# A change to a kernel

A Trainium2 kernel in raw Bass. Each change is traced through the code before it is run; then its result is given, and at the end why.

## The inputs

From the reference program:

~~~python
D_MODEL = 1024
BATCH = 1
SEQ = 256
DEPTH = 2
GRID_W = 64
CTX_LEN = 256
RET_HEADS = 4
RET_QK_HEAD = 128
RET_V_HEAD = 256
RET_QK_WIDTH = RET_HEADS * RET_QK_HEAD
RET_V_WIDTH = RET_HEADS * RET_V_HEAD
CONV_WIDTH = 1024
CONV_TAPS = 3
D_FF = 2816
CHUNK = 128
N_MOD = 9
ROPE_BASE = 10000.0
NORM_EPS = 1e-6
IN_SECTIONS = (RET_QK_WIDTH, RET_V_WIDTH, RET_QK_WIDTH, RET_V_WIDTH, CONV_WIDTH, CONV_WIDTH, CONV_WIDTH, D_MODEL, D_MODEL)
IN_WIDTH = 2 * RET_QK_WIDTH + 2 * RET_V_WIDTH + 3 * CONV_WIDTH + 2 * D_MODEL
KV_WIDTH = RET_QK_WIDTH + RET_V_WIDTH
kernel_name = "hybrid_retention_shortconv_macaron_dit"
_drawn_inputs = setup_inputs
def setup_inputs(seed: int = 0) -> dict:
    key = jax.random.key(seed)
    ks = jax.random.split(key, 20)
    def nrm(k, shape, scale=1.0):
        return jax.random.normal(k, shape, jnp.float32) * scale
    base_decay = jnp.log1p(-jnp.power(2.0, -5.0 - jnp.arange(RET_HEADS, dtype=jnp.float32)))
    return {
        "x": nrm(ks[0], (BATCH, SEQ, D_MODEL)),
        "c": nrm(ks[1], (BATCH, D_MODEL)),
        "ctx": nrm(ks[2], (BATCH, CTX_LEN, D_MODEL)),
        "c_ctx": nrm(ks[3], (D_MODEL,)),
        "norm_w": 1.0 + nrm(ks[4], (DEPTH, 3, D_MODEL), 0.05),
        "w_mod": nrm(ks[5], (DEPTH, D_MODEL, N_MOD * D_MODEL), 0.3 * D_MODEL ** -0.5),
        "b_mod": nrm(ks[6], (DEPTH, N_MOD * D_MODEL), 0.02),
        "ffn1_w_up": nrm(ks[7], (DEPTH, D_MODEL, 2 * D_FF), D_MODEL ** -0.5),
        "ffn1_w_down": nrm(ks[8], (DEPTH, D_FF, D_MODEL), D_FF ** -0.5),
        "w_in": nrm(ks[9], (DEPTH, D_MODEL, IN_WIDTH), D_MODEL ** -0.5),
        "ret_log_decay": base_decay[None, None, :] * (1.0 + nrm(ks[10], (DEPTH, 2, RET_HEADS), 0.05)),
        "conv_w": nrm(ks[11], (DEPTH, CONV_TAPS, CONV_WIDTH), CONV_TAPS ** -0.5),
        "w_ret_out": nrm(ks[12], (DEPTH, RET_V_WIDTH, D_MODEL), RET_V_WIDTH ** -0.5),
        "w_conv_out": nrm(ks[13], (DEPTH, CONV_WIDTH, D_MODEL), CONV_WIDTH ** -0.5),
        "w_out": nrm(ks[14], (DEPTH, D_MODEL, D_MODEL), D_MODEL ** -0.5),
        "ffn2_w_up": nrm(ks[15], (DEPTH, D_MODEL, 2 * D_FF), D_MODEL ** -0.5),
        "ffn2_w_down": nrm(ks[16], (DEPTH, D_FF, D_MODEL), D_FF ** -0.5),
        "final_norm_w": 1.0 + nrm(ks[17], (D_MODEL,), 0.05),
    }
def setup_inputs(seed=0):
    import zlib
    import numpy as np
    out = dict(_drawn_inputs(seed))
    spreads = {}
    factors = {'c_ctx': 3.007, 'norm_w': 2.982}
    for name, (base, spread) in spreads.items():
        noise = np.random.default_rng([zlib.crc32(name.encode()), seed]).standard_normal(out[name].shape)
        drawn = base * np.exp(spread * noise) if base else spread * noise
        out[name] = __import__('jax').numpy.asarray(drawn.astype(out[name].dtype))
    for name, factor in factors.items():
        out[name] = (out[name] * factor).astype(out[name].dtype)
    return out
~~~

## The kernel

This version passes the check below. Parts that the changes do not touch are left out, as marked.

~~~python
import math
from contextlib import ExitStack
import numpy as np
import concourse.bass as bass
from concourse import mybir
F32 = mybir.dt.float32
F32R = mybir.dt.float32r
ACT = mybir.ActivationFunctionType
ALU = mybir.AluOpType
AXX = mybir.AxisListType.X
P = 128
D = 1024
KT = D // P
NX = 256
NC = 256
DEPTH = 2
# ... lines 17 to 59 left out
HALF = 256
# ... lines 61 to 64 left out
        self.bank, self.use = bank, use
class Stage:
    def __init__(self, kind, layer, T, which=0):
        self.kind, self.layer, self.T, self.which = kind, layer, T, which
        self.segs = T // NX
        self.cols = slice(0, T)
        self.split = 0
# ... lines 72 to 81 left out
    def acc(self, bank):
        self.uses[bank] += 1
        return Acc(bank, self.uses[bank])
# ... lines 85 to 100 left out
def plan():
    p = Plan()
    def stage(kind, layer, T, units, operands=0, which=0):
# ... lines 104 to 108 left out
        if s.wide and kind in ("up", "q", "g", "conv", "gates"):
# ... lines 110 to 121 left out
    for layer in range(DEPTH):
        last = layer == DEPTH - 1
# ... lines 124 to 163 left out
    for at, s in enumerate(p.stages):
        after = p.stages[at + 1] if at + 1 < len(p.stages) else None
# ... lines 166 to 172 left out
        elif s.kind in ("up", "k"):
# ... lines 174 to 207 left out
        elif s.kind == "g":
            for c in range(s.early, s.n):
                s.acc.append(p.acc(c if s.wide else c % 4))
        elif s.kind in ("conv", "gates"):
            s.acc = []
            for c in range(s.n):
                totals(s.u + c, 1)
                s.acc.append(p.acc(c % (8 if s.wide and s.kind == "conv" else 4)))
        elif s.rows:
# ... lines 217 to 219 left out
            if s.kind == "down":
                s.rest_acc = p.acc(0)
            if s.kind == "out":
                after.halves = [p.hn, p.hn + 1]
                p.hn += 2
        elif s.kind in ("down", "out"):
# ... lines 226 to 232 stand in the diff
                    if c == 0:
                        s.acc.append(p.acc(n % 4))
            totals(s.u + (KT - s.split) * pt, s.split * pt)
            order = [(n, None) for n in range(KT - s.split)]
            for h in range(2):
                order += [(n, h) for n in range(KT - s.split, KT)]
# ... lines 239 to 250 stand in the diff
    user, uses = {}, {}
    for s in p.stages:
        rows = s.layer == DEPTH - 1 and s.T == NX
        for c in range(s.n):
            u = s.u + c
            slot = (u + (rows and s.kind in ("up", "down"))) % SLOTS
# ... lines 257 to 262 left out
            elif rows and s.kind == "down" and JF - 8 <= c < JF - 4:
# ... lines 264 to 268 left out
def build(nc, x, c, ctx_in, c_ctx, norm_w, w_mod, b_mod, up1, down1, w_in, log_decay, conv_w,
# ... lines 270 to 282 left out
    Y = place("Y", [P, KT, 2, 512], F32R)
    zone = cursor[0]
    cursor[0] += 98304
    Z = place("Z", [P, JF, 2, 512], F32R, zone)
# ... lines 287 to 302 left out
    M = place("M", [P, KT, 2, 512], F32R, zone + 65536)
    PARTS = place("PARTS", [P, 2, 2, 512], F32, zone + 90112)
# ... lines 305 to 313 left out
    S = place("S", [P, JF, 2, 512], F32, zone)
# ... lines 315 to 320 left out
    SQACC = place("SQACC", [P, 512])
    RB = place("RB", [P, 512])
    CV = place("CV", [P, 512])
# ... lines 324 to 328 left out
    ONES = place("ONES", [P, P])
# ... lines 330 to 341 left out
    with es:
        B = [es.enter_context(nc.psum_tensor(f"bank{i}", [P, 512], F32)) for i in range(8)]
        def sem(name):
            return es.enter_context(nc.semaphore(name))
        raw_landed = [sem(f"raw_landed{s}") for s in range(SLOTS + 5)]
        mod_landed = [sem(f"mod_landed{s}") for s in range(2)]
        drained = [sem(f"drained{b}") for b in range(8)]
        wm_landed = [sem(f"wm_landed{b}") for b in range(16)]
        c_landed, vec_landed, keep_landed, lg_landed, mixc_landed = (
            sem("c_landed"), sem("vec_landed"), sem("keep_landed"), sem("lg_landed"), sem("mixc_landed"))
        x_landed = [sem("x_landed"), sem("ctx_landed")]
        gate_done, half_copied, taken = sem("gate_done"), sem("half_copied"), sem("taken")
        gates_set, gate_rows, final_landed = sem("gates_set"), sem("gate_rows"), sem("final_landed")
        ht_turned, row_done, xrow_done, xsq_done, ssb_done = (
            sem("ht_turned"), sem("row_done"), sem("xrow_done"), sem("xsq_done"), sem("ssb_done"))
# ... lines 357 to 364 stand in the diff
            sem("sq_done"), sem("sqsum_done"), sem("ss_done"), sem("rb_done"))
        y_done, yhi_done, ylo_done, amul_done, gate_set = (
            sem("y_done"), sem("yhi_done"), sem("ylo_done"), sem("amul_done"), sem("gate_set"))
        rot_landed = [sem("k_swapped"), sem("q_swapped")]
        rope_part, rope_done = sem("rope_part"), sem("rope_done")
        kq_hi, kq_lo = sem("kq_hi"), sem("kq_lo")
        v_hi, v_lo, p_hi, p_lo = sem("v_hi"), sem("v_lo"), sem("p_hi"), sem("p_lo")
        exp_done, dec_part, dec_done = sem("exp_done"), sem("dec_part"), sem("dec_done")
        score_done, ov_done, osq_done, osum_done, on_done = (
            sem("score_done"), sem("ov_done"), sem("osq_done"), sem("osum_done"), sem("on_done"))
        hss_done, hrb_done = sem("hss_done"), sem("hrb_done")
        half_row_done, half_scaled, half_base_done = (
            sem("half_row_done"), sem("half_scaled"), sem("half_base_done"))
        mod_step, mod_fin, mod_sum, mods_ready = (
            sem("mod_step"), sem("mod_fin"), sem("mod_sum"), sem("mods_ready"))
        small_set, vec_turned, x_turned = (
            sem("small_set"), sem("vec_turned"), sem("x_turned"))
        c_turned, sc_wide, wm_used, cols_done, mods0_done = (
            sem("c_turned"), sem("sc_wide"), sem("wm_used"), sem("cols_done"), sem("mods0_done"))
        x_summed, ctx_summed, x_rooted, x_inverse, diag_done, rb0_done = (
            sem("x_summed"), sem("ctx_summed"), sem("x_rooted"), sem("x_inverse"), sem("diag_done"), sem("rb0_done"))
        xn_done, full_done, y0_hi, y0_lo = (
            sem("xn_done"), sem("full_done"), sem("y0_hi"), sem("y0_lo"))
        left_done, right_done, out_stored = sem("left_done"), sem("right_done"), sem("out_stored")
# ... lines 389 to 423 left out
        HCOLS = (slice(0, HALF), slice(HALF, 2 * HALF))
        def drain_wait(eng, acc):
            eng.wait_ge(drained[acc.bank], acc.use)
        def bank_wait(eng, acc):
            if acc.use > 1:
                eng.wait_ge(drained[acc.bank], acc.use - 1)
        def prob(part, h, t):
            x, c = ((PXR, PCR), (PXH, PCH), (PXL, PCL))[part]
# ... lines 432 to 434 left out
        def unit_words(u):
            for s in stages:
                if s.u <= u < s.u + s.n:
                    short = s.kind == "down" and not s.rows and (u - s.u) % 3 == 2
                    return (JF - 2 * KT) * P if short else UW
            return UW
        def piece_index(sec, k):
            return KT * (sec - 2) + k
# ... lines 443 to 449 stand in the diff
                slot = pl.slot[u]
                if pl.prior[u] is not None:
                    sp.wait_ge(unit_done, pl.prior[u] + 1)
                dst = raw_weights(u)
                if slot < SLOTS:
                    dst = dst.rearrange("p (k n) -> p k n", k=src.shape[1])
# ... lines 456 to 543 left out
        def _(pe):
            mm = nc.tensor.matmul
# ... lines 546 to 550 left out
            def wide_unit(u, bank, X, cols, operands):
                pe.wait_ge(hi_done, u + 1)
# ... lines 553 to 556 left out
                pe.wait_ge(lo_done, u + 1)
                for k in range(KT):
                    ins = mm(bank[:, 0:HALF], wblock(u, 1, k), X[:, k, 0, cols], start=False, stop=(k == KT - 1))
                ins.then_inc(unit_done, 1)
            def mod_total(u):
                if u in pl.totals:
                    sec = pl.totals[u]
                    bank_wait(pe, pl.total_acc[sec])
                    pe.wait_ge(mod_fin, 8 * (sec - 1))
                    mm(B[5][:, 0:64], CK[:, CK_QS:CK_QS + P], MR[:], start=True, stop=True).then_inc(mod_sum, 1)
            def unit(s, cc, acc, X, k0=0, nk=KT, first=True, end=True, operands=None):
                u = s.u + cc
                mod_total(u)
                if first:
                    bank_wait(pe, acc)
                if s.wide:
                    return wide_unit(u, B[acc.bank], X, s.cols, operands)
                pe.wait_ge(lo_done, u + 1)
                for kk in range(nk):
                    if operands is not None:
                        pe.wait_ge(oplo_done, operands + k0 + kk + 1)
                    ins = block_mm(B[acc.bank][:, 0:s.T], u, kk, X, k0 + kk, s.cols,
                                   first and kk == 0, end and kk == nk - 1)
                ins.then_inc(unit_done, 1)
            def first_products(s, h, cols, k, units):
                y = KT * s.halves[h]
                pe.wait_ge(yhi_done, y + k + 1)
                for cc in units:
                    for part in range(2):
                        mm(B[cc][:, cols], wblock(s.u + cc, part, k), Y[:, k, 0, cols],
                           start=(k == 0 and part == 0), stop=False)
                pe.wait_ge(ylo_done, y + k + 1)
                for cc in units:
                    ins = mm(B[cc][:, cols], wblock(s.u + cc, 0, k), Y[:, k, 1, cols],
                             start=False, stop=(k == KT - 1))
# ... lines 592 to 598 stand in the diff
                pe.wait_ge(lo_done, s.u + 3)
# ... lines 600 to 613 stand in the diff
                into = halves2(B[bank][:])
                mm(into, X[:, k, 0, TCOLS[t]], w[0], start=(k == 0), stop=False)
                mm(into, X[:, k, 0, TCOLS[t]], w[1], start=False, stop=False)
                return mm(into, X[:, k, 1, TCOLS[t]], w[0], start=False, stop=(k == s.n - 1))
            def row_product_half(s, k, t, c, e, X, bank):
                w = [weights(s.u + k, part) for part in range(2)]
                w = [halves2(a[:, 512 * c:512 * c + 512]) if pl.slot[s.u + k] < SLOTS else a[:, c, :, :] for a in w]
                into = halves2(B[bank][:])[:, 0, :]
                mm(into, X[:, k, 0, TCOLS[t]], w[0][:, e, :], start=(e == 1 and k == s.n - 4), stop=False)
                mm(into, X[:, k, 0, TCOLS[t]], w[1][:, e, :], start=False, stop=False)
                return mm(into, X[:, k, 1, TCOLS[t]], w[0][:, e, :], start=False, stop=(k == s.n - 1))
            def last_bank(s, X, operands):
                row_product(s, s.n - 5, 1, 1, X, s.acc[3].bank).then_inc(unit_done, 1)
                bank_wait(pe, s.rest_acc)
                for e, acc in enumerate((s.acc[3], s.rest_acc)):
                    for k in range(s.n - 4, s.n):
                        ins = row_product_half(s, k, 1, 1, e, X, acc.bank)
                        if e == 1:
                            ins.then_inc(unit_done, 1)
                    if e == 0:
                        ins.then_inc(half_row_done, 1)
            def row_stage(s, X, operands, between=None):
                last = s.n - 5
                for k in range(last):
                    pe.wait_ge(lo_done, s.u + k + 1)
                    pe.wait_ge(oplo_done, operands + k + 1)
                    for i in range(4):
                        if k == 0:
                            bank_wait(pe, s.acc[i])
                        ins = row_product(s, k, i // 2, i % 2, X, s.acc[i].bank)
                    ins.then_inc(unit_done, 1)
                for i in range(4):
# ... lines 646 to 648 left out
                    for k in range(last, s.n):
                        if i == 0:
                            pe.wait_ge(lo_done, s.u + k + 1)
                            pe.wait_ge(oplo_done, operands + k + 1)
                        ins = row_product(s, k, i // 2, i % 2, X, s.acc[i].bank)
                        if i == 3:
                            ins.then_inc(unit_done, 1)
# ... lines 656 to 667 left out
            def row_units(s, t, between=None):
                if t == 0:
                    for cc in range(4):
                        bank_wait(pe, s.acc[cc])
                        pe.wait_ge(lo_done, s.u + cc + 1)
                for k in range(KT):
# ... lines 674 to 676 left out
                    for cc in range(4):
                        hi, lo = wblock(s.u + cc, 0, k), wblock(s.u + cc, 1, k)
                        if k:
                            mm(B[cc][:, TCOLS[t]], lo, Y[:, k, 0, TCOLS[t]], start=False, stop=False)
                        ins = mm(halves2(B[cc][:])[:, :, TCOLS[t]], hi, Y[:, k, :, TCOLS[t]],
                                 start=(k == 0), stop=(k == KT - 1))
                        if k == 0:
                            mm(B[cc][:, TCOLS[t]], lo, Y[:, k, 0, TCOLS[t]], start=False, stop=False)
                        if t == 1 and k == KT - 1:
                            ins.then_inc(unit_done, 1)
            def keep_clock(n, bank=6):
                for _ in range(n):
                    mm(B[bank][:, 0:P], ONES[:], ONES[:], start=True, stop=True)
            def sumsq(s, h):
# ... lines 691 to 700 stand in the diff
            ident = CK[:, CK_ID:CK_ID + P]
            pe.wait_ge(c_landed, 32)
            nc.tensor.transpose(B[6][:, 0:2 * KT], CROWS[:], ident[0:2 * KT, 0:2 * KT]).then_inc(c_turned, 1)
            keep_clock(6, 3)
            for s in stages:
                T = s.T
                if s.kind == "ada":
                    up_s = follows(s)
                    def modulation(b):
                        g, sec = b // 4, 1 - b % 4 // 2
                        acc = s.rows[g][sec]
                        if b % 2 == 0:
                            bank_wait(pe, acc)
                        pe.wait_ge(wm_landed[b], 16)
                        for kk in range(4):
                            ins = mm(B[acc.bank][32 * kk:32 * kk + 32, 0:GROUP], SCW[:, 4 * (b % 2) + kk, :],
# ... lines 717 to 719 left out
                    def columns(g, sec):
                        acc = s.cols_acc[g][sec]
                        bank_wait(pe, acc)
# ... lines 723 to 727 left out
                    def first_units(ks, units):
                        for cc in units:
                            if 0 in ks:
                                bank_wait(pe, up_s.acc[cc])
                                pe.wait_ge(lo_done, up_s.u + cc + 1)
                        for k in ks:
# ... lines 734 to 739 left out
                            for cc in units:
                                ins = mm(B[cc][:], HI[cc][:, k * P:(k + 1) * P], Y[:, k, 1, :],
                                         start=False, stop=(k == KT - 1))
                                if k == KT - 1:
                                    ins.then_inc(unit_done, 1)
                    for half in range(2):
                        pe.wait_ge(x_landed[half], 16)
                        for k in range(KT):
                            if half == 0:
                                bank_wait(pe, s.turn[k])
# ... lines 750 to 754 left out
                    bank_wait(pe, s.vec_acc)
# ... lines 756 to 765 left out
                    bank_wait(pe, s.rb_acc)
                    pe.wait_ge(diag_done, 4)
                    mm(B[6][:], ONES[:], DIAG[:], start=True, stop=True).then_inc(rb0_done, 1)
# ... lines 769 to 804 left out
                elif s.kind in ("up", "k"):
                    before = stages[stages.index(s) - 1]
# ... lines 807 to 833 left out
                elif s.kind == "ret":
# ... lines 835 to 842 left out
                    def scores(h):
                        for half in range(2):
                            acc = s.sc[h, half]
                            bank_wait(pe, acc)
# ... lines 847 to 850 left out
                        if not small:
                            bank_wait(pe, s.sc[h, 2])
# ... lines 853 to 856 left out
                    def outputs(h):
# ... lines 858 to 861 left out
                        for e in range(s.nO):
                            pe.wait_ge(p_lo, s.score + s.nP * h + 2 + e)
                            bank_wait(pe, s.pv[h, e])
# ... lines 865 to 874 left out
                    def head_sumsq(h):
                        pe.wait_ge(osum_done, s.hh + h + 1)
                        bank_wait(pe, s.hs[h])
# ... lines 878 to 898 left out
                elif s.kind == "gates":
                    for cc in range(s.n):
                        ready = {2: s.o - 2 * KT, 3: s.o - KT}.get(cc)
                        unit(s, cc, s.acc[cc], (Y, Y, R, C)[cc % 4], operands=ready)
                        if s.wide and cc in (8, 12, 16, 20):
                            i = cc // 4 - 2
                            a = follows(s).ht[i]
                            bank_wait(pe, a)
# ... lines 907 to 915 left out
                elif s.kind in ("down", "out"):
                    X, pt = (Z, 3) if s.kind == "down" else (M, 1)
                    nx = follows(s)
                    for n in range(KT - s.split):
                        for part in range(pt):
                            nk = min(KT, JF - KT * part)
                            ready = s.o - (JF if s.kind == "down" else KT) if n == 0 else None
                            unit(s, n * pt + part, s.acc[n], X, KT * part, nk, part == 0, part == pt - 1, ready)
                    tail = range(s.u + (KT - s.split) * pt, s.u + s.n)
# ... lines 925 to 934 stand in the diff
                            for kk in range(nk):
                                ins = block_mm(bank, u, kk, X, KT * part + kk, cols,
# ... lines 937 to 946 stand in the diff
            split_at = [0]
            def split_upto(u):
                while split_at[0] <= min(u, last_u - 1):
                    v = split_at[0]
                    split_at[0] += 1
                    act.wait_ge(raw_landed[pl.slot[v]], pl.landed[v])
                    A(weights(v, 0), raw_weights(v), ACT.Copy).then_inc(hi_done, 1)
# ... lines 954 to 957 left out
                        act.wait_ge(mod_step, 2 * (i - 1))
                    layer, within = sec // SECTIONS, sec % SECTIONS
                    act.dma_start(MODRAW[i % 2][:], w_mod[layer][k * P:(k + 1) * P, within * UW:(within + 1) * UW]
                                  ).then_inc(mod_landed[i % 2], 16)
            def step(u):
                split_upto(u + LEAD)
# ... lines 964 to 970 stand in the diff
                    dst = SQACC[:, cols]
                elif n == KT - 1:
                    dst = CV[:, cols]
                else:
                    if n > 2:
                        act.wait_ge(sqsum_done, s.add[n - 2, None])
                    dst = TMP[:, n % 2, cols]
                A(dst, H[:, n, cols], ACT.Square).then_inc(sq_done, 1)
            def root(s, h):
                cols, acc = HCOLS[h], s.ss_acc[h]
                act.wait_ge(ss_done, s.halves[h] + 1)
                A(RB[:, cols], B[4][:, 0:HALF], ACT.Sqrt, bias=EPST[:, 0:1], scale=1.0 / D).then_inc(drained[acc.bank], 1)
            def y_hi(s, h, ks):
                cols = HCOLS[h]
                which = 2 * s.which if s.kind == "up" else 1
                shift = MODS[:, SECTIONS * s.layer + 3 * which, h, :]
                for k in ks:
                    act.wait_ge(y_done, KT * s.halves[h] + k + 1)
                    A(Y[:, k, 0, cols], TMP[:, k % 4, cols], ACT.Identity, bias=shift[:, k:k + 1]).then_inc(yhi_done, 1)
            def upper_half(s, cc, dst):
                act.wait_ge(unit_done, s.u + cc + 1)
# ... lines 992 to 998 left out
            def row_square(r, t, c):
# ... lines 1000 to 1003 left out
                A(halves2(CV[:]), xrow(t, c), ACT.Square, accum_out=SS4[:, 2 * t + c:2 * t + c + 1]).then_inc(xsq_done, 1)
# ... lines 1005 to 1017 left out
            def y_rows(s, t, ks):
                for k in ks:
                    act.wait_ge(y_done, KT * s.halves[t] + k + 1)
                    A(Y[:, k, 0, TCOLS[t]], TMP[:, k % 4, 0:P], ACT.Copy).then_inc(yhi_done, 1)
# ... lines 1022 to 1033 left out
            def mix_load(s):
                if s.kind == "k":
                    act.wait_ge(unit_done, s.u)
# ... lines 1037 to 1050 left out
            A(SC[:].rearrange("p c k -> p (c k)"), B[6][:, 0:2 * KT], ACT.Silu).then_inc(drained[6], 1)
# ... lines 1052 to 1058 left out
            for s in stages:
# ... lines 1060 to 1099 left out
                elif s.kind == "up":
                    for cc in range(s.n):
# ... lines 1102 to 1115 left out
                        elif cc % 2 == 0:
                            act.wait_ge(unit_done, s.u + cc + 1)
                            if j > 1:
                                drain_wait(act, s.acc[2 * (j - 2) + 1])
                            A(TMP[:, o % 2, cols], B[s.acc[cc].bank][:, cols], ACT.Silu
                              ).then_inc(drained[s.acc[cc].bank], 1)
# ... lines 1122 to 1127 left out
                elif s.rows and s.kind == "out":
                    nx = follows(s)
# ... lines 1130 to 1147 left out
                elif s.rows:
# ... lines 1149 to 1151 left out
                    for t in range(2):
# ... lines 1153 to 1157 left out
                        else:
                            for e in range(2):
                                act.wait_ge(xrow_done, 8 + e)
                                act.wait_ge(xsq_done, 7 + e)
                                A(CV[:, 0:HALF], xrow(1, 1)[:, e, :], ACT.Square, accum_out=SSQ[:, e:e + 1]).then_inc(xsq_done, 1)
# ... lines 1163 to 1171 left out
                elif s.kind in ("down", "out"):
                    pt = 3 if s.kind == "down" else 1
                    nx = follows(s)
                    for n in range(KT - s.split):
                        for part in range(pt):
                            step(s.u + n * pt + part)
                        square(s, n, None, s.acc[n])
                    tail = KT - s.split
                    for u in range(s.u + tail * pt, s.u + s.n):
                        mod_loads(u)
# ... lines 1182 to 1195 stand in the diff
                    dst = KTT if s.kind == "k" else QTT
                    for cc in range(4):
                        step(s.u + cc)
                        if s.kind == "q" and cc == 1:
                            swapped(s.layer, 0, KTT, stages[stages.index(s) - 1].acc)
                        if s.wide:
                            upper_half(s, cc, TMP[:, cc, HALF:2 * HALF])
                            continue
                        act.wait_ge(unit_done, s.u + cc + 1)
                        A(dst[:, cc, cols], B[s.acc[cc].bank][:, cols], ACT.Copy, scale=scale
                          ).then_inc(drained[s.acc[cc].bank], 1)
                elif s.kind == "v":
# ... lines 1208 to 1210 left out
                    for cc in range(8):
# ... lines 1212 to 1226 left out
                        if cc % 4 == 3:
                            act.wait_ge(unit_done, s.u + cc + 1)
                            for tt in range(4):
                                b = s.acc[4 * (cc // 4) + tt].bank
                                A(VR[s.layer][cc // 4][:, :, tt, :], B[b][:].rearrange("p (a n) -> p a n", a=2), ACT.Copy
                                  ).then_inc(drained[b], 1)
                        if cc == 4:
                            value_hi(s, 0)
                elif s.kind == "ret":
                    def head_out(h):
                        for e in range(s.nO):
                            act.wait_ge(ov_done, s.ov + s.nO * h + e + 1)
                            A(O[:, 2 * h:2 * h + 2, e * NX:(e + 1) * NX],
                              B[s.pv[h, e].bank][:].rearrange("p (a b) -> p a b", a=2), ACT.Copy
                              ).then_inc(drained[s.pv[h, e].bank], 1)
# ... lines 1242 to 1247 left out
                    def head_root(h):
# ... lines 1249 to 1252 left out
                        A(RB[:, cols], B[b][:, cols], ACT.Sqrt, bias=EPST[:, 0:1], scale=1.0 / DV
                          ).then_inc(drained[b], 1)
# ... lines 1255 to 1325 left out
                elif s.kind == "gates":
                    for cc in range(s.n):
# ... lines 1328 to 1360 left out
                        elif role == 1:
# ... lines 1362 to 1364 left out
                            A(CV[:, cols], B[s.acc[cc].bank][:, cols], ACT.Sigmoid
                              ).then_inc(drained[s.acc[cc].bank], 1)
# ... lines 1367 to 1372 left out
        def _(dve):
# ... lines 1374 to 1376 left out
            def split_upto(u):
                while split_at[0] <= min(u, last_u - 1):
                    v = split_at[0]
                    split_at[0] += 1
                    dve.wait_ge(hi_done, v + 1)
                    V_.tensor_tensor(weights(v, 1), raw_weights(v), weights(v, 0).bitcast(F32), ALU.subtract).then_inc(lo_done, 1)
# ... lines 1383 to 1393 left out
            def mod_reduce(sec):
                dve.wait_ge(mod_step, 2 * KT * (sec - 1))
                for r in range(4):
# ... lines 1397 to 1401 left out
                    V_.tensor_reduce(MR[:, 16 * r:16 * r + 16], MT[:].rearrange("p (b k) -> p b k", k=32),
                                     AXX, ALU.add).then_inc(mod_fin, 1)
            def mod_store(sec):
# ... lines 1405 to 1414 left out
                ins.then_inc(drained[5], 1)
# ... lines 1416 to 1432 left out
            def add_square(s, n, h=None):
                cols = s.cols if h is None else HCOLS[h]
                dve.wait_ge(sq_done, s.sq[n, h])
                if s.add[n, h] > 1:
                    dve.wait_ge(sqsum_done, s.add[n, h] - 1)
                square = CV[:, cols] if n == KT - 1 else TMP[:, n % 2, cols]
                V_.tensor_tensor(SQACC[:, cols], SQACC[:, cols], square, ALU.add).then_inc(sqsum_done, 1)
            norm_count, gate_count = [0], [0]
            def norm_scale(s):
# ... lines 1442 to 1445 left out
                for cond in range(2):
                    V_.scalar_tensor_tensor(AMUL[:, cond, :], section(s.layer, 3 * which + 1)[:, cond, :], 1.0, w,
                                            ALU.add, ALU.mult).then_inc(amul_done, 1)
            def reciprocal(s, h):
                n = s.halves[h]
                drain_wait(dve, s.ss_acc[h])
# ... lines 1452 to 1458 stand in the diff
                def y_lo(k):
                    dve.wait_ge(yhi_done, y + k + 1)
                    V_.scalar_tensor_tensor(Y[:, k, 1, cols], TMP[:, k % 4, cols], shift[:, h, k:k + 1],
                                            Y[:, k, 0, cols].bitcast(F32), ALU.add, ALU.subtract).then_inc(ylo_done, 1)
                for k in range(KT):
                    if k >= 4:
                        dve.wait_ge(ylo_done, y + k - 3)
                    V_.scalar_tensor_tensor(TMP[:, k % 4, cols], H[:, k, cols], AMUL[:, h, k:k + 1], RB[:, cols],
# ... lines 1467 to 1472 stand in the diff
                mods_wait(SECTIONS * s.layer + sec)
                gate_count[0] += 1
                V_.tensor_scalar(GATE[:], section(s.layer, sec), factor, None, ALU.mult).then_inc(gate_set, 1)
                dve.wait_ge(gate_set, gate_count[0])
            def residual(s, n, acc, h=None, to=0):
                for cond in range(s.segs) if h is None else (h,):
                    cols = HCOLS[cond]
                    src = cols if h is None else HCOLS[to]
# ... lines 1481 to 1486 stand in the diff
                V_.tensor_copy(gate_row(r, c).rearrange("p a (b q) -> p a b q", b=2), rows[:, c, :, :, :]).then_inc(dense, 1)
            def row_residual(s, r, t, c):
                i = 2 * t + c
                acc, part = s.acc[i], PARTS[:, c, :, HALF:2 * HALF]
                if i < 3:
                    dve.wait_ge(row_done, 3 * r + i + 1)
                else:
                    dve.wait_ge(unit_done, s.u + s.n)
                V_.tensor_tensor(part, halves2(B[acc.bank][:]), gate_row(r, c), ALU.mult).then_inc(drained[acc.bank], 1)
                drain_wait(dve, acc)
                V_.tensor_tensor(xrow(t, c), part, xrow(t, c), ALU.add).then_inc(xrow_done, 1)
            def last_residual(s, e):
                part, x = PARTS[:, 1, :, HALF:2 * HALF], xrow(1, 1)
                if e == 0:
                    dve.wait_ge(half_row_done, 1)
                    V_.tensor_tensor(part, halves2(B[s.acc[3].bank][:]), gate_row(1, 1), ALU.mult).then_inc(half_scaled, 1)
                    dve.wait_ge(half_scaled, 1)
                    V_.tensor_tensor(x, part, x, ALU.add).then_inc(xrow_done, 1)
                else:
                    dve.wait_ge(xrow_done, 8)
                    dve.wait_ge(unit_done, s.u + s.n)
# ... lines 1508 to 1510 left out
                    V_.tensor_tensor(x[:, 1, :], part[:, 1, :], x[:, 1, :], ALU.add).then_inc(xrow_done, 1)
            def row_inverse(r, t):
                dve.wait_ge(xroot_done, 2 * r + t + 1)
                V_.reciprocal(RT4[:, t:t + 1], RT4[:, t:t + 1]).then_inc(xinv_done, 1)
            def xn_rows(t):
# ... lines 1516 to 1518 left out
                V_.tensor_scalar(halves2(SQACC[:]), xrow(t, 0), RT4[:, t:t + 1], None, ALU.mult).then_inc(xn_left, 1)
# ... lines 1520 to 1539 left out
            def merge(s, cc, src, dst=None):
                dve.wait_ge(half_copied, s.hc + cc + 1)
                acc = s.acc[cc]
                V_.tensor_tensor(src if dst is None else dst, B[acc.bank][:, 0:HALF], src, ALU.add
                                 ).then_inc(drained[acc.bank], 1)
# ... lines 1545 to 1553 left out
            V_.memset(ONES[:], 1.0).then_inc(small_set, 1)
# ... lines 1555 to 1560 left out
            for s in stages:
                T, cols = s.T, s.cols
                if s.kind == "ada":
                    def mods0(g, sec):
# ... lines 1565 to 1569 left out
                        V_.tensor_tensor(MODS[:, sec, :, 2 * g:2 * g + 2],
                                         B[acc.bank][:, 0:4].rearrange("p (m c) -> p c m", c=2),
                                         both(VT[:, at:at + 2]), ALU.add).then_inc(drained[acc.bank], 1)
# ... lines 1573 to 1645 left out
                elif s.kind == "up":
                    for cc in range(s.n):
# ... lines 1648 to 1659 left out
                        elif cc % 2 == 1:
                            if cc > 1:
                                operand_lo(s, o - 1, Z)
                            dve.wait_ge(unit_done, u + 1)
                            drain_wait(dve, s.acc[cc - 1])
                            V_.tensor_tensor(TMP[:, 2 + o % 2, cols], B[s.acc[cc].bank][:, cols], TMP[:, o % 2, cols],
                                             ALU.mult).then_inc(drained[s.acc[cc].bank], 1)
                        mod_work(u)
                    operand_lo(s, s.o + JF - 1, Z)
                elif s.rows and s.kind == "out":
                    nx = follows(s)
# ... lines 1671 to 1709 left out
                elif s.kind in ("down", "out"):
                    pt = 3 if s.kind == "down" else 1
                    nx = follows(s)
                    set_gate(s)
                    for n in range(KT - s.split):
                        for part in range(pt):
                            step(s.u + n * pt + part)
                            if part < pt - 1:
                                mod_work(s.u + n * pt + part)
                        dve.wait_ge(unit_done, s.u + (n + 1) * pt)
                        residual(s, n, s.acc[n]).then_inc(drained[s.acc[n].bank], 1)
                        if 0 < n < KT - 1:
                            add_square(s, n)
                        mod_work(s.u + n * pt + pt - 1)
                    tail = KT - s.split
                    for u in range(s.u + tail * pt, s.u + s.n):
# ... lines 1726 to 1744 stand in the diff
                        if s.wide:
                            merge(s, cc, TMP[:, cc, HALF:2 * HALF], QTT[:, cc, cols])
                        mod_work(s.u + cc)
                elif s.kind == "v":
                    def heads2(ap):
                        return ap.rearrange("p (a n) -> p a n", a=1).broadcast_to([P, 2, NX])
                    cos, sin = heads2(CM[:, CM_COS:CM_COS + NX]), heads2(CM[:, CM_SIN:CM_SIN + NX])
                    at = stages.index(s)
                    dve.wait_ge(mixc_landed, 16 * (s.layer + 1))
                    for cc in range(8):
                        step(s.u + cc)
                        if cc < 4:
# ... lines 1757 to 1773 left out
                            V_.tensor_tensor(src, a, b, ALU.add).then_inc(rope_done, 1)
# ... lines 1775 to 1780 left out
                        if 2 <= cc < 6:
# ... lines 1782 to 1788 left out
                            V_.tensor_tensor(DEC[:, h, 0:2, :].rearrange("p a n -> p (a n)"), G4[:, 0, :], G4[:, 1, :],
                                             ALU.add).then_inc(dec_done, 1)
                            dve.wait_ge(exp_done, e + 4)
                            V_.tensor_tensor(DEC[:, h, 2:4, :].rearrange("p a n -> p (a n)"), G4[:, 2, :], G4[:, 3, :],
                                             ALU.add).then_inc(dec_done, 1)
                        if cc == 6:
                            value_lo(s, 0)
                elif s.kind == "ret":
                    nP, nO = s.nP, s.nO
                    dve.wait_ge(dec_done, 2 * HEADS * (s.layer + 1))
                    def probs(h):
                        if h >= 2:
                            dve.wait_ge(ov_done, s.ov + nO * (h - 1))
                        for t in range(nP):
# ... lines 1803 to 1806 left out
                            V_.tensor_tensor(dst, B[bank][:].rearrange("p (a n) -> p a n", a=2), d, ALU.mult
                                             ).then_inc(drained[bank], 1)
# ... lines 1809 to 1813 left out
                    def head_norm(h):
                        drain_wait(dve, s.hs[h])
                        V_.reciprocal(RB[:, cols], RB[:, cols]).then_inc(hrb_done, 1)
# ... lines 1817 to 1820 left out
                    def head_sum(h):
                        dve.wait_ge(osq_done, s.hh + h + 1)
                        t = TMP[:, 2 * (h % 2), cols]
                        V_.tensor_tensor(t, t, TMP[:, 2 * (h % 2) + 1, cols], ALU.add).then_inc(osum_done, 1)
# ... lines 1825 to 1976 left out
def kernel(**inputs):
# ... lines 1978 to 1982 left out
    for name in _INS + ["keep", "mix"]:
        a = np.ascontiguousarray(inputs[name] if name in inputs else tables[name])
        arrays[f"in_{name}_dram"] = a
        args.append(nc.dram_tensor(f"in_{name}_dram", a.shape, mybir.dt.from_np(a.dtype), kind="ExternalInput").ap())
    args.append(nc.dram_tensor("out_0_dram", (1, NX, D), F32, kind="ExternalOutput").ap())
# ... lines 1988 to 1990 left out
~~~

## The check

Each version is built for the chip and then run in the instruction-level simulator with its race detector on. The run must end, and the outputs must be finite and agree with the reference within bounds. A version can fail by a data race, a semaphore race, a deadlock, NaN or inf, wrong values, a read of memory that it has not written, or a refusal by the build. The simulator fills memory that was never written with NaN and refuses most reads of bytes that still belong to an earlier tile.

## Change 1, to the kernel above

~~~diff
--- before.py
+++ after.py
@@ -226,7 +226,6 @@
             pt = 3 if s.kind == "down" else 1
             s.split = 1 if s.kind == "down" else 2
             s.acc, s.sq, s.add = [], {}, {}
-            last = KT if s.split == 1 else KT - 1
             for n in range(KT - s.split):
                 for c in range(pt):
                     totals(s.u + n * pt + c, 1)
@@ -239,12 +238,14 @@
             for n, h in order:
                 p.sq += 1
                 s.sq[n, h] = p.sq
-                if 0 < n < last:
+                if n:
                     p.add += 1
                     s.add[n, h] = p.add
-            p.splits += 1
             s.splits = p.splits
-            s.half_acc = [p.acc(7), p.acc(6)]
+            p.splits += s.split
+            s.half_acc = [[p.acc(7)], [p.acc(6)] * s.split]
+            if s.split == 2:
+                s.half_acc[0].append(p.acc(3))
             after.halves = [p.hn, p.hn + 1]
             p.hn += 2
             after.ss_acc = [p.acc(4) for _ in after.halves]
@@ -357,8 +358,8 @@
         xroot_done, xinv_done, xn_left, xn_right, xn_turned, scaled, dense = (
             sem("xroot_done"), sem("xinv_done"), sem("xn_left"), sem("xn_right"), sem("xn_turned"), sem("scaled"),
             sem("dense"))
-        hi_done, lo_done, unit_done, half_done = (
-            sem("hi_done"), sem("lo_done"), sem("unit_done"), sem("half_done"))
+        hi_done, lo_done, unit_done, half_done, tail_added = (
+            sem("hi_done"), sem("lo_done"), sem("unit_done"), sem("half_done"), sem("tail_added"))
         prod_done, ophi_done, oplo_done, mix_done = (
             sem("prod_done"), sem("ophi_done"), sem("oplo_done"), sem("mix_done"))
         sq_done, sqsum_done, ss_done, rb_done = (
@@ -443,7 +444,7 @@
         def follows(s):
             return stages[stages.index(s) + 1]
         def last_add(s, h):
-            return s.add[KT - s.split, h]
+            return s.add[KT - 1, h]
         @block.sync
         def _(sp):
             def load(u, src):
@@ -592,7 +593,7 @@
                     if h == 1 and k == KT - 1:
                         ins.then_inc(unit_done, 1)
             def first_four(s, after_out, between):
-                for cc in range(4):
+                for cc in range(4 if after_out else 3):
                     mod_total(s.u + cc)
                 for cc in range(3):
                     bank_wait(pe, s.acc[cc])
@@ -600,14 +601,19 @@
                 for h, cols in enumerate(HCOLS):
                     for k in range(KT):
                         first_products(s, h, cols, k, range(3))
-                        if h == 0 and k == (KT - 1 if after_out else 5):
+                        if h == 0 and k == (5 if after_out else 2):
                             between()
+                    if not after_out:
+                        continue
                     if h == 0:
                         bank_wait(pe, s.acc[3])
                         pe.wait_ge(lo_done, s.u + 4)
                     for k in range(KT):
                         ins = block_mm(B[3][:, cols], s.u + 3, k, Y, k, cols, k == 0, k == KT - 1)
-                ins.then_inc(unit_done, 1)
+                if after_out:
+                    ins.then_inc(unit_done, 1)
+                else:
+                    unit(s, 3, s.acc[3], Y)
             def row_product(s, k, t, c, X, bank):
                 w = [weights(s.u + k, part) for part in range(2)]
                 w = [halves2(a[:, 512 * c:512 * c + 512]) if pl.slot[s.u + k] < SLOTS else a[:, c, :, :] for a in w]
@@ -691,10 +697,7 @@
                 bank_wait(pe, follows(s).ss_acc[h])
                 pe.wait_ge(sqsum_done, last_add(s, h))
                 cols = HCOLS[h]
-                if s.split == 2:
-                    pe.wait_ge(sq_done, s.sq[KT - 1, h])
-                    mm(B[4][:, 0:HALF], ONES[:], CV[:, cols], start=True, stop=False)
-                mm(B[4][:, 0:HALF], ONES[:], SQACC[:, cols], start=(s.split == 1), stop=True).then_inc(ss_done, 1)
+                mm(B[4][:, 0:HALF], ONES[:], SQACC[:, cols], start=True, stop=True).then_inc(ss_done, 1)
             pe.wait_ge(small_set, 1)
             keep_clock(16, 3)
             pe.wait_ge(keep_landed, 16)
@@ -925,10 +928,11 @@
                     for u in tail:
                         mod_total(u)
                     for h, cols in enumerate(HCOLS):
-                        bank_wait(pe, s.half_acc[h])
                         for i, u in enumerate(tail):
                             part, to = i % pt, i // pt
-                            bank = B[s.half_acc[h].bank][:, to * HALF:(to + 1) * HALF]
+                            if part == 0 and (h == 0 or to == 0):
+                                bank_wait(pe, s.half_acc[h][to])
+                            bank = B[s.half_acc[h][to].bank][:, HCOLS[h * to]]
                             nk = min(KT, JF - KT * part)
                             if h == 0:
                                 pe.wait_ge(lo_done, u + 1)
@@ -937,10 +941,10 @@
                                                part == 0 and kk == 0, part == pt - 1 and kk == nk - 1)
                                 if h == 1 and kk == nk - 1:
                                     ins.then_inc(unit_done, 1)
-                                if h == 1 and i == 0 and kk == (6 if s.kind == "down" else 5):
+                                if h == 1 and i == 0 and kk == 4:
                                     sumsq(s, 0)
-                        if h == 0:
-                            ins.then_inc(half_done, 1)
+                            if h == 0 and part == pt - 1:
+                                ins.then_inc(half_done, 1)
         @block.scalar
         def _(act):
             A = nc.scalar.activation
@@ -964,7 +968,10 @@
                 mod_loads(u)
             def square(s, n, h, acc):
                 cols = s.cols if h is None else HCOLS[h]
-                drain_wait(act, acc)
+                if h == 1 and n < KT - 1:
+                    act.wait_ge(tail_added, 1)
+                else:
+                    drain_wait(act, acc)
                 if n == 0:
                     if follows(s).halves[0]:
                         act.wait_ge(ss_done, follows(s).halves[0])
@@ -1182,14 +1189,17 @@
                     split_upto(nx.u + 2)
                     A(RT4[:, 3:4], EPST[:, 0:1], ACT.Sqrt)
                     for n in range(tail, KT):
-                        square(s, n, 0, s.half_acc[0])
+                        square(s, n, 0, s.half_acc[0][n - tail])
+                    if s.kind == "out":
+                        split_upto(nx.u + 3)
                     root(nx, 0)
-                    y_hi(nx, 0, range(KT))
+                    y_hi(nx, 0, range(6))
                     for n in range(tail, KT):
-                        square(s, n, 1, s.half_acc[1])
-                    split_upto(nx.u + 3)
+                        square(s, n, 1, s.half_acc[1][n - tail])
+                    y_hi(nx, 0, range(6, KT))
                     mix_load(nx)
                     root(nx, 1)
+                    split_upto(nx.u + 3)
                     y_hi(nx, 1, range(KT))
                 elif s.kind == "k" or s.kind == "q":
                     scale = DK ** -0.5 if s.kind == "k" else 1.0
@@ -1452,7 +1462,7 @@
                 V_.reciprocal(RB[:, HCOLS[h]], RB[:, HCOLS[h]]).then_inc(rb_done, 1)
                 dve.wait_ge(rb_done, n + 1)
                 dve.wait_ge(amul_done, 2 * norm_count[0])
-            def norm(s, h):
+            def norm(s, h, before=None):
                 which = 2 * s.which if s.kind == "up" else 1
                 shift = section(s.layer, 3 * which)
                 cols, y = HCOLS[h], KT * s.halves[h]
@@ -1467,6 +1477,13 @@
                                             ALU.mult, ALU.mult).then_inc(y_done, 1)
                     if k:
                         y_lo(k - 1)
+                    if before is not None and k == 5:
+                        for n in range(KT - before.split, KT):
+                            tail_residual(before, n, 1)
+                    elif before is not None and k > 5:
+                        n = k if before.split == 2 else KT - 1
+                        if k == 6 or before.split == 2:
+                            add_square(before, n, 1)
                 y_lo(KT - 1)
             def set_gate(s):
                 sec, factor = (5, 1.0) if s.kind == "out" else (6 * s.which + 2, 0.5)
@@ -1481,6 +1498,18 @@
                     ins = V_.scalar_tensor_tensor(H[:, n, cols], B[acc.bank][:, src], GATE[:, cond, n:n + 1],
                                                   H[:, n, cols], ALU.mult, ALU.add)
                 return ins
+            def tail_residual(s, n, h):
+                to = n - (KT - s.split)
+                if h == 0:
+                    dve.wait_ge(half_done, s.splits + to + 1)
+                else:
+                    dve.wait_ge(unit_done, s.u + s.n)
+                acc = s.half_acc[h][to]
+                ins = residual(s, n, acc, h, h * to)
+                if h == 0 or n == KT - 1:
+                    ins.then_inc(drained[acc.bank], 1)
+                else:
+                    ins.then_inc(tail_added, 1)
             def gate_row_dense(r, c):
                 dve.wait_ge(gate_rows, 32 + 16 * 7)
                 rows = MODACC[:, r, :].rearrange("p (q c a b) -> p c a b q", c=2, a=2, b=2)
@@ -1726,19 +1755,15 @@
                         mod_work(u)
                     split_upto(nx.u + 2)
                     norm_scale(nx)
-                    for h in range(2):
-                        if h == 0:
-                            dve.wait_ge(half_done, s.splits)
-                        else:
-                            dve.wait_ge(unit_done, s.u + s.n)
-                        for to in range(s.split):
-                            ins = residual(s, tail + to, s.half_acc[h], h, to)
-                        ins.then_inc(drained[s.half_acc[h].bank], 1)
-                        add_square(s, tail, h)
-                        if h == 1:
-                            split_upto(nx.u + 3)
-                        reciprocal(nx, h)
-                        norm(nx, h)
+                    for n in range(tail, KT):
+                        tail_residual(s, n, 0)
+                        add_square(s, n, 0)
+                    if s.kind == "out":
+                        split_upto(nx.u + 3)
+                    reciprocal(nx, 0)
+                    norm(nx, 0, s)
+                    reciprocal(nx, 1)
+                    norm(nx, 1)
                 elif s.kind == "k" or s.kind == "q":
                     for cc in range(4):
                         step(s.u + cc)
~~~

### Trace

1. The hunks, in order.
- Plan 226, 239: `last` goes; every `n > 0` gets an `s.add` number; `s.splits` becomes a base count; `half_acc` becomes nested, banks 7 (and 3 for "out") for h=0, bank 6 for h=1.
- 357: new semaphore `tail_added`.
- 443: `last_add` reads `s.add[KT - 1, h]`.
- 592, 600: `first_four` moves `between()` to k=5 or k=2; after "down", unit 3 runs through `unit`.
- 691: `sumsq` loses the `CV` matmul and its `sq_done` wait.
- 925, 937: TensorE tail waits per bank, writes `HCOLS[h * to]`, `sumsq(s, 0)` at kk=4, `half_done` per tail tile.
- 964: `square` waits on `tail_added >= 1` for h=1, n<7.
- 1182: ScalarE puts the h=1 squares between `y_hi` k=5 and k=6; `split_upto(nx.u + 3)` moves.
- 1452 to 1481: `norm(..., before)`, new `tail_residual`.
- 1726: VectorE tail reordered; `split_upto(nx.u + 3)` only for "out".

2. Counts. "down": split 1, tail n=7, old `last` = 8, so the adds are unchanged. "out": tail n=6,7; order (0..5,None),(6,0),(7,0),(6,1),(7,1). With base a the adds are n=1..5 as a+1..a+5, then a+6..a+9 in that order. VectorE issues n=1..5 in the loop, (6,0),(7,0) in the tail loop, (6,1) at k=6, (7,1) at k=7. The orders agree. For "down", k=6 gives `n = KT - 1` once and k=7 adds nothing. `half_done`: the first "down" has `splits` 0 and waits for 1; the next "out" has 1 and waits for 2 and 3; TensorE increments once per tail tile at h=0. The numbers match.

3. Banks. "out": h=0 writes B7[0:256] and B3[0:256]; h=1 writes B6[0:256] then B6[256:512]. The second group's start flag clears the written bits of bank 6, but the first group has ended and the data stay, as the Trainium skill page "PSUM — Partial Sum Buffer" states. Both h=1 reads wait `unit_done >= s.u + s.n`, the last matmul into B6, so no read overlaps a write in that bank. Bank 3 was last taken by `s.acc[3]` (n=3), and `bank_wait(pe, s.half_acc[0][1])` waits for that drain. `[p.acc(6)] * s.split` is one use, and `drained[6]` rises once, at n=7.

4. Can the semaphores cycle? TensorE reaches `sumsq(s, 0)` at h=1, i=0, kk=4 and needs `sqsum_done >= add[7,0]`. That needs square (7,0), residual (7,0) and `half_done`, whose increments are issued earlier on TensorE. In `norm(nx, 0, s)` VectorE at k=5 has issued `y_done` y+6 and `y_lo(4)`, then waits `unit_done`, which TensorE gives before the next stage. At k=6 the wait `ylo_done >= y+3` is met, `y_lo(5)` needs `y_hi` k=5, issued before the squares, and the add needs square (6,1). At k=7 `y_lo(6)` needs `y_hi` k=6, behind square (7,1), which needs only `drained[6]` from k=5. The chain runs through.

5. The moved split. After "down", `first_four` needs `lo_done >= s.u + 3`, covered by `split_upto(nx.u + 2)`. VectorE no longer splits `nx.u + 3` here; the `step` calls of the next stage that would do it are printed for "k" and left out for "up". ScalarE splits it after `root(nx, 1)`, which needs `ss_done` from `between()` at k=2; that needs `add[7,1]`, issued at VectorE k=6. No printed wait closes a loop.

6. Does square (6,1) clash in `TMP`? It writes `TMP[:, 0, 256:512]` while the h=0 norm uses `TMP[:, k % 4, 0:256]`; the columns are disjoint. Its earlier reader is add n=4 over `s.cols`, covered by `act.wait_ge(sqsum_done, s.add[n - 2, None])`. For n=7 the branch `elif n == KT - 1` takes `CV` first, so the absent key `(5, None)` question never arises there, and `(4, None)` exists. `CV[:, cols]` is now read by `add_square` after `sq_done >= s.sq[7, h]`. `norm(nx, 1)` rewrites `TMP[:, 0, 256:512]` after `reciprocal(nx, 1)`, whose drain wait follows `ss_done` and so `add[7,1]`. Ordered.

7. `tail_added`. The increment is `ins.then_inc(tail_added, 1)` for h=1, n=6, once per "out" stage that takes this branch; the wait is the constant `act.wait_ge(tail_added, 1)`. A second such stage would find the value already 1. How many such stages exist? DEPTH is 2. The branch `elif s.rows and s.kind == "out"` stands before it on ScalarE and VectorE, and the printed `rows = s.layer == DEPTH - 1 and s.T == NX` puts the row form in layer 1. `last_residual` waits `xrow_done >= 8`, and `row_done` is counted as `3 * r + i + 1`: four `row_residual` increments for r=0, three for r=1, one from e=0 make 8. So exactly two row stages run, an "out" (r=0) and a "down" (r=1). With one "out" per layer, layer 1 takes the row form and layer 0 alone takes this branch. The semaphore goes from 0 to 1 once. "down" has only n=7, which uses `drain_wait`. The definition of `s.rows` itself is left out.

8. What does that wait order? Residual (6,1) writes `H[:, 6, 256:512]`; square (6,1) reads it after the increment attached to that instruction. In the same `norm` call VectorE reads `H[:, k, 0:256]`, other columns. Residual (6,0) to square (6,0) goes by `drained[7]`, residual (7,0) by `drained[3]`. `norm(nx, 0)` reads `H[:, 6..7, 0:256]` after `reciprocal`, whose drain of bank 4 follows those squares. `norm(nx, 1)` reads the h=1 columns by the same chain.

9. Reuse of banks by the next stage. B6's next user waits `drained[6]`, raised by residual (7,1); residual (6,1) precedes it on VectorE, whose queue is strict FIFO by the same PSUM page, and both only read the bank. For bank 3, `p.acc(3)` is called in this stage's plan before the next stage's accumulators, so `bank_wait(pe, s.acc[3])` in `first_four` waits for residual (7,0). B4: `sumsq` h=1 keeps `bank_wait(pe, ss_acc[h])`, and with `start=True, stop=True` it is one complete group.

10. `GATE` and `SQACC`. The h=1 residuals read `GATE` inside the norm, before the next `set_gate`, with many waited instructions between. The removed `sq_done` wait on TensorE is replaced: `add[7,h]` waits for `sq_done` and `sumsq` waits for the add. The next stage's n=0 square rewrites `SQACC` after `act.wait_ge(ss_done, follows(s).halves[0])`, which counts both matmuls. `CV` is now freed by `sqsum_done`, and `root(nx, 1)` on ScalarE follows it through `ss_done`. The sum holds all eight squares per half, so the values keep their meaning. After "down", `mod_total` for unit 3 still runs once, inside `unit`.

11. Weighing. Counts, banks and wait chains close on printed lines. The riskiest new access is square (6,1) reading `H[:, 6, 256:512]`, closed by `act.wait_ge(tail_added, 1)` against a single increment, as step 7 counts. The residual risk lies in the left-out `step` and `between` lines of the next stage, where a deadlock or race could sit. The version is expected to pass.

Verdict before the run: it passes the check (chance of passing: 77 in 100).

### Result

The version passed the check. It also gave the right result on a Trainium2 chip.

## Why change 1 passed

A near version failed with a data race:

~~~text
PsumBankConflict: PSUM bank conflict (core 0): DVE READ(bank7) and the earlier PE WRITE(bank7) both use PSUM bank 7, partitions 0-31, and nothing orders them: the earlier instruction is PE instruction #4221 and engine DVE is only synchronized with PE instructions through #4197.
Prior Instruction I-5836 :  PE Matmult out=[dt.float32@bank7_set+256:[[512, 128], [1, 256]]] in=[dt.float32r@M_72_set+7168:[[8192, 128], [1, 256]], dt.float32r@LO5_120_set+896:[[1024, 128], [1, 128]]] start_tensor_calc=False stop_tensor_calc=True tile_size=(128, 128) tile_position=(0, 0)  update:S[half_done]++1
[cut]
~~~

From that version to this one (the hunks that bear on the fault; 3 others are left out):

~~~diff
--- before.py
+++ after.py
@@ -244,5 +244,7 @@
             s.splits = p.splits
             p.splits += s.split
-            s.half_acc = [p.acc(7), p.acc(6)]
+            s.half_acc = [[p.acc(7)], [p.acc(6)] * s.split]
+            if s.split == 2:
+                s.half_acc[0].append(p.acc(3))
             after.halves = [p.hn, p.hn + 1]
             p.hn += 2
@@ -927,8 +929,9 @@
                         mod_total(u)
                     for h, cols in enumerate(HCOLS):
-                        bank_wait(pe, s.half_acc[h])
                         for i, u in enumerate(tail):
                             part, to = i % pt, i // pt
-                            bank = B[s.half_acc[h].bank][:, to * HALF:(to + 1) * HALF]
+                            if part == 0 and (h == 0 or to == 0):
+                                bank_wait(pe, s.half_acc[h][to])
+                            bank = B[s.half_acc[h][to].bank][:, HCOLS[h * to]]
                             nk = min(KT, JF - KT * part)
                             if h == 0:
@@ -1497,12 +1500,13 @@
                 return ins
             def tail_residual(s, n, h):
-                to, pt = n - (KT - s.split), s.n // KT
+                to = n - (KT - s.split)
                 if h == 0:
                     dve.wait_ge(half_done, s.splits + to + 1)
                 else:
-                    dve.wait_ge(unit_done, s.u + (n + 1) * pt)
-                ins = residual(s, n, s.half_acc[h], h, to)
-                if n == KT - 1:
-                    ins.then_inc(drained[s.half_acc[h].bank], 1)
+                    dve.wait_ge(unit_done, s.u + s.n)
+                acc = s.half_acc[h][to]
+                ins = residual(s, n, acc, h, h * to)
+                if h == 0 or n == KT - 1:
+                    ins.then_inc(drained[acc.bank], 1)
                 else:
                     ins.then_inc(tail_added, 1)
~~~

The exposed place is the h=0 tail of the "out" stage. The change increments `half_done` once per tail tile, so VectorE may read tile n=6 while TensorE still writes tile n=7. The Trainium skill page "PSUM — Partial Sum Buffer" gives the rule: two engines on one bank and quadrant at once collide even at different columns, and must be semaphore-guarded by bank and quadrant, not by address. `s.half_acc[0].append(p.acc(3))` with `bank = B[s.half_acc[h][to].bank][:, HCOLS[h * to]]` puts n=6 in bank 7 and n=7 in bank 3. For h=1 both tiles share bank 6, and `dve.wait_ge(unit_done, s.u + s.n)` holds both reads until the last matmul.

The near version kept `s.half_acc = [p.acc(7), p.acc(6)]`, both h=0 tiles in bank 7. The message names the write: I-5836, into `bank7_set+256` from `M_72_set`, updating `half_done`, the last matmul of n=7. The residual of n=7 waits for that very increment, so the unordered DVE read is the residual of n=6, released by `dve.wait_ge(half_done, s.splits + to + 1)` with `to` 0, one increment earlier. Its `unit_done` wait of `s.u + (n + 1) * pt` would likely leave the same overlap in bank 6 (the printed message reports only bank 7). In the original kernel both tiles also shared bank 7, protected by a single `half_done` increment after the whole tail.

The trace in hindsight. The forecast was right. Step 3 decided it: separate banks 7 and 3 for h=0, and both bank 6 reads behind `unit_done >= s.u + s.n`. It never asked why bank 3 was needed, and step 11 ranked the `tail_added` read as riskiest, whereas the near version broke on bank sharing. Step 6 is false in one detail: it calls the key `(5, None)` absent, but `order` holds `(n, None)` for n up to 5 in "out" and up to 6 in "down", so `s.add[5, None]` exists; its conclusion stands. Step 2 assumed `p.splits` starts at 0 with the stage order unprinted; step 5 rested in part on left-out `step` calls; step 7 inferred one such "out" stage without the definition of `s.rows`; step 9 assumed the next stage takes bank 3 afterwards. The pass and the chip result settle the doubts about `step`, `between` and `tail_added` for this configuration.

To carry over. When a completion semaphore is made finer so that a PSUM reader starts after one accumulation group, check whether TensorE still writes another group into the same bank; disjoint columns do not separate them, a different bank or a wait for the last matmul into that bank does here.
